# A change to a kernel

A Trainium2 kernel in raw Bass. Each change is traced through the code before it is run; then its result is given, and at the end why.

## The inputs

From the reference program:

~~~python
D_MODEL = 1024
BATCH = 1
SEQ = 256
DEPTH = 2
HEAD_DIM = 64
ROPE_THETA = 10000.0
NORM_EPS = 1e-6
N_MIXERS = 2
N_MOD = 6
A_Q_HEADS = D_MODEL // HEAD_DIM
A_KV_HEADS = A_Q_HEADS // 4
A_RADIUS = 128
B_GROUPS = ((128, 1), (512, 4), (2048, 16))
B_HEADS = D_MODEL // (2 * HEAD_DIM)
N_EXPERTS = 16
N_EXPERT_GROUPS = 4
TOP_K = 2
D_EXPERT = D_MODEL // 2
N_A_LAYERS = (DEPTH + 1) // 2
N_B_LAYERS = DEPTH // 2
kernel_name = 'hybrid_window_dilated_moe_encoder'
_drawn_inputs = setup_inputs
def setup_inputs(seed: int = 0) -> dict:
    key = jax.random.key(seed)
    ks = jax.random.split(key, 18)
    def nrm(k, shape, scale):
        return jax.random.normal(k, shape, jnp.float32) * scale
    x = nrm(ks[0], (BATCH, SEQ, D_MODEL), 1.0)
    c = nrm(ks[1], (BATCH, D_MODEL), 1.0)
    positions = jnp.arange(SEQ, dtype=jnp.int32)[None, :] + jax.random.randint(ks[2], (BATCH, 1), 0, 4096, dtype=jnp.int32)
    ada_w = nrm(ks[3], (DEPTH, D_MODEL, N_MOD * D_MODEL), 0.5 * D_MODEL ** -0.5)
    ada_b = nrm(ks[4], (DEPTH, N_MOD * D_MODEL), 0.02)
    norm_mix_g = 1.0 + nrm(ks[5], (DEPTH, D_MODEL), 0.05)
    norm_ffn_g = 1.0 + nrm(ks[6], (DEPTH, D_MODEL), 0.05)
    a_w_qkv = nrm(ks[7], (N_A_LAYERS, D_MODEL, (A_Q_HEADS + 2 * A_KV_HEADS) * HEAD_DIM), D_MODEL ** -0.5)
    a_w_o = nrm(ks[8], (N_A_LAYERS, A_Q_HEADS * HEAD_DIM, D_MODEL), (A_Q_HEADS * HEAD_DIM) ** -0.5)
    a_sink = nrm(ks[9], (N_A_LAYERS, A_Q_HEADS), 1.0)
    b_w_qkv = nrm(ks[10], (N_B_LAYERS, D_MODEL, len(B_GROUPS) * 3 * B_HEADS * HEAD_DIM), D_MODEL ** -0.5)
    b_w_o = nrm(ks[11], (N_B_LAYERS, B_HEADS * HEAD_DIM, D_MODEL), (B_HEADS * HEAD_DIM) ** -0.5)
    router_w = nrm(ks[12], (D_MODEL, N_EXPERTS), D_MODEL ** -0.5)
    router_bias = nrm(ks[13], (N_EXPERTS,), 0.01)
    exp_w_gate = nrm(ks[14], (DEPTH, N_EXPERTS, D_MODEL, D_EXPERT), D_MODEL ** -0.5)
    exp_w_up = nrm(ks[15], (DEPTH, N_EXPERTS, D_MODEL, D_EXPERT), D_MODEL ** -0.5)
    exp_w_down = nrm(ks[16], (DEPTH, N_EXPERTS, D_EXPERT, D_MODEL), D_EXPERT ** -0.5)
    final_norm_g = 1.0 + nrm(ks[17], (D_MODEL,), 0.05)
    return {'x': x, 'c': c, 'positions': positions, 'ada_w': ada_w, 'ada_b': ada_b,
            'norm_mix_g': norm_mix_g, 'norm_ffn_g': norm_ffn_g,
            'a_w_qkv': a_w_qkv, 'a_w_o': a_w_o, 'a_sink': a_sink,
            'b_w_qkv': b_w_qkv, 'b_w_o': b_w_o,
            'router_w': router_w, 'router_bias': router_bias,
            'exp_w_gate': exp_w_gate, 'exp_w_up': exp_w_up, 'exp_w_down': exp_w_down,
            'final_norm_g': final_norm_g}
def setup_inputs(seed=0):
    import zlib
    import numpy as np
    out = dict(_drawn_inputs(seed))
    spreads = {}
    factors = {'a_sink': 8.0}
    for name, (base, spread) in spreads.items():
        noise = np.random.default_rng([zlib.crc32(name.encode()), seed]).standard_normal(out[name].shape)
        drawn = base * np.exp(spread * noise) if base else spread * noise
        out[name] = __import__('jax').numpy.asarray(drawn.astype(out[name].dtype))
    for name, factor in factors.items():
        out[name] = (out[name] * factor).astype(out[name].dtype)
    return out
~~~

## The kernel

This version passes the check below. Parts that the changes do not touch are left out, as marked.

~~~python
from contextlib import ExitStack
import numpy as np
import concourse.bass as bass
from concourse import mybir
ALU = mybir.AluOpType
ACT = mybir.ActivationFunctionType
F32 = mybir.dt.float32
I32 = mybir.dt.int32
AX_X = mybir.AxisListType.X
P = 128
S, D = 256, 1024
NT = S // P
KD = D // P
HD = 64
HALF = HD // 2
A_HEADS, A_KV = 16, 4
B_HEADS, B_GRPS = 8, 3
E, GRP = 16, 4
F = 512
KF = F // P
C = 64
# ... lines 22 to 27 left out
SCALE = float(HD) ** -0.5
# ... lines 29 to 34 left out
IDENT, ONES, TRI, IOTA, INVF = 0, P, 2 * P, 3 * P, 3 * P + S
N_CONST = INVF + HALF
def token_of_row():
    t = np.arange(S).reshape(S // 16, 4, 4)
    return t.transpose(2, 1, 0).reshape(S)
def constants():
# ... lines 41 to 44 left out
    c[:, IOTA:IOTA + S] = np.arange(S)
    c[:, INVF:] = (10000.0 ** (-np.arange(0, HD, 2) / HD)).astype(np.float32)
# ... lines 47 to 50 left out
    own = np.stack([gap[:P, :P], gap[P:, P:]], 1)
# ... lines 52 to 56 left out
def plan_loads():
    order = [("ada", 0, 0, j) for j in range(4)]
    order += [("qkv", 0, j) for j in range(3)]
    order += [("ada", 0, 1, j) for j in range(4)] + [("ada", 0, 2, j) for j in range(4)]
# ... lines 61 to 68 stand in the diff
LOAD = {name: n for n, name in enumerate(ORDER)}
def plan_units():
    units = [(0, c, t, "kv" if c == 2 else "q") for c in range(3) for t in range(NT)]
    units += [(1, c, t, "qkv"[c % 3]) for c in range(9) for t in range(NT)]
    return units
UNITS = plan_units()
def plan_heads():
    return [(0, 0, h, False) for h in range(A_HEADS)] + \
           [(1, g, h, g > 0) for g in range(B_GRPS) for h in range(B_HEADS)]
HEADS = plan_heads()
RUNS = {(0, 0): (range(0, 6), range(0, 16)),
# ... lines 80 to 86 stand in the diff
GATHERS = PAIRS + 1
def ropes_before(u):
    return sum(k != "v" for _, _, _, k in UNITS[:u])
def v_copies_before(u):
    return sum("v" in k for _, _, _, k in UNITS[:u])
class Own:
    def __init__(self, eng, sem):
        self.eng, self.sem, self.n, self.turn = eng, sem, 0, 0
    def __call__(self, ins):
        self.n += 1
        ins.then_inc(self.sem, 1)
        self.eng.wait_ge(self.sem, self.turn + self.n)
def build(nc, x, c, positions, ada_w, ada_b, norm_mix_g, norm_ffn_g, a_w_qkv, a_w_o, a_sink, b_w_qkv,
          b_w_o, router_w, router_bias, exp_w_gate, exp_w_up, exp_w_down, final_norm_g, const, mask, out):
    ctx = ExitStack()
    with ctx:
# ... lines 103 to 110 left out
        hT = sb("hT", [P, KD, S])
# ... lines 112 to 116 left out
        yxg = sb("yxg", [P, 2 * D])
# ... lines 118 to 126 left out
        pwT = sb("pwT", [P, S])
        x_part = sb("x_part", [P, KD * C])
        x_xg = x_part[:, :].rearrange("p (k s) -> p k s", s=C)
        x_pwT = sb("x_pwT", [P, S])
# ... lines 131 to 148 left out
        blk = sb("blk", [P, 2, 2 * X_BLOCKS + 1], I32)
        ps = ctx.enter_context(nc.psum_tensor("ps", [P, 8, 512], F32))
        ident = cst[:, IDENT:IDENT + P]
        ones = cst[:, ONES:ONES + P]
# ... lines 153 to 161 stand in the diff
        STEPS = B_GRPS * B_HEADS
        nm = area(11776, STEPS * NT).rearrange("p (s t) -> p s t", t=NT)
        den = area(11824, STEPS * NT).rearrange("p (s t) -> p s t", t=NT)
        esk = area(11872, A_HEADS * NT).rearrange("p (s t) -> p s t", t=NT)
        mx = area(11904, NT)
        aw = area(11906, 3 * STEPS * NT).rearrange("p (j s t) -> p j s t", j=3, t=NT)
        rt = area(0, 320).rearrange("p (j n) -> p j n", j=10)
        rr = area(320, 128).rearrange("p (j n) -> p j n", j=4)
        xb = area(448, 144).rearrange("p (j n) -> p j n", j=6)
        xcmp = area(592, 2 * X_BLOCKS * E).rearrange("p (j n) -> p j n", j=2)
        xsum = area(816, 4 * X_BLOCKS).rearrange("p (j n) -> p j n", j=4)
        slot_raw = area(848, NT * E).rearrange("p (t e) -> p t e", e=E)
# ... lines 174 to 176 left out
        shift_row = x_part[:, 2 * KD * E + E:2 * KD * E + 2 * E]
        oA = o_all[:, 0:2048].rearrange("p (t n) -> p t n", t=NT)
        oB = o_all.rearrange("p (g t n) -> p g t n", g=B_GRPS, t=NT)
        xnf = xn[:, :, :, :].rearrange("p t k n -> p (t k n)")
# ... lines 181 to 186 stand in the diff
        junk = area(4096, 2048).rearrange("p (t n) -> p t n", t=NT)
        xT = hT
        x_gate, x_up, x_down = (area(SLOT * j, SLOT) for j in range(3))
        ang, turns, raw, k1, k2 = (area(7168 + 64 * j, 64) for j in range(5))
        ct = area(7488, 2 * KD).rearrange("p (j k) -> p j k", j=2)
# ... lines 192 to 200 left out
        xn_ready, xn_turned = sem("xn_ready"), sem("xn_turned")
        hT_dve, hT_act = sem("hT_dve"), sem("hT_act")
        x_turned, xT_act, xT_dve, shift_summed = sem("x_turned"), sem("xT_act"), sem("xT_dve"), sem("shift_summed")
        projected, rope_read, roped = sem("projected"), sem("rope_read"), sem("roped")
        v_copied, qk_turned, qk_copied = sem("v_copied"), sem("qk_turned"), sem("qk_copied")
        scored, masked, negmax, exped = sem("scored"), sem("masked"), sem("negmax"), sem("exped")
        sink_exped, p_turned, pT_copied = sem("sink_exped"), sem("p_turned"), sem("pT_copied")
        pv_done, o_copied = sem("pv_done"), sem("o_copied")
# ... lines 209 to 224 left out
        def slot_of(name):
            return ring[LOAD[name] % RING]
        def arrived(eng, name):
            n = LOAD[name]
            eng.wait_ge(landed[n % RING], 16 * (n // RING + 1))
        def last_use(name):
            kind, layer = name[0], name[1]
            if kind == "ada":
                return ada_read, 12 * layer + 4 * name[2] + name[3] + 1
            if kind == "qkv":
                return projected, 6 * layer + 2 * name[2] + 2
            if kind == "wo":
# ... lines 237 to 239 left out
        def source(name):
            kind, layer = name[0], name[1]
            if kind == "ada":
# ... lines 243 to 245 left out
            if kind == "qkv":
# ... lines 247 to 258 left out
        def as_chunks(t, n):
            return t[:, :].rearrange("p (k n) -> p k n", n=n)
        def rows_of(dram, q):
            return dram.rearrange("(a b c) d -> c b a d", a=S // 16, b=4, c=4)[q]
# ... lines 263 to 268 stand in the diff
            def load(name):
                n = LOAD[name]
                if n >= RING:
                    sp.wait_ge(*last_use(ORDER[n - RING]))
                t = slot_of(name)
                width = {"ada": 2048, "qkv": 512, "wo": D}[name[0]]
                sp.dma_start(as_chunks(t, width), source(name)).then_inc(landed[n % RING], 16)
            def load_experts(layer):
                base = LOAD[("moe", layer, 0)]
                def one_pair(i, first):
                    for j in range(6):
                        n = base + j
                        if first:
# ... lines 282 to 286 left out
                        sp.dma_start(as_chunks(ring[n % RING], D if j // 2 == 2 else F),
# ... lines 288 to 310 left out
        def _(act):
# ... lines 312 to 329 left out
            def rotary_tables():
                act.wait_ge(angles, 2)
                for t in range(NT):
                    cols = slice(t * HALF, (t + 1) * HALF)
                    act.activation(cos2[:, t, 0:HALF], ang[:, cols], ACT.Sin).then_inc(tables, 1)
                    act.activation(cos2[:, t, HALF:HD], ang[:, cols], ACT.Sin).then_inc(tables, 1)
                    act.activation(sin2[:, t, HALF:HD], turns[:, cols], ACT.Sin).then_inc(tables, 1)
# ... lines 337 to 350 left out
            def modulate(layer):
                act.wait_ge(mod_read, PIECES[layer, 0] + 1)
                for b in (1, 3):
                    act.wait_ge(xn_turned, 4 * layer + b + 1)
                    for k in (2 * b, 2 * b + 1):
                        act.activation(hT[:, k, :], ps[:, b, (k % 2) * S:(k % 2 + 1) * S], ACT.Identity,
                                       bias=colm[:, layer, 1, k:k + 1], scale=colm[:, layer, 0, k:k + 1])\
                           .then_inc(hT_act, 1)
            def norm_before_ffn(layer):
                n = 2 * layer + 1
                fetch_sqrt()
                for t in range(NT):
                    act.wait_ge(x_updated, 2 * n + t - 1)
                    act.activation(junk[:, t], xs[:, t], ACT.Square, accum_out=ss[:, t:t + 1]).then_inc(squared, 1)
                    if t == 0:
                        for b in range(2):
                            act.wait_ge(x_turned, 4 * layer + b + 1)
                            act.activation(xT[:, 4 * b:4 * b + 4, 0:P], ps[:, b, :].rearrange("p (k t) -> p k t", t=P),
# ... lines 369 to 408 stand in the diff
                    col = group * B_HEADS + h
                    if s - steps[0] in side:
                        side[s - steps[0]]()
# ... lines 412 to 426 stand in the diff
                for b in (range(4) if layer == 0 else range(2)):
                    if b % 2:
                        act.wait_ge(o_turned, (0, 4)[layer] + b + 1)
                        act.activation(oT[:, 2 * b:2 * b + 2, :], ps[:, b, :].rearrange("p (c t) -> p c t", t=S),
                                       ACT.Copy).then_inc(oT_act, 1)
            def experts(layer):
# ... lines 433 to 436 left out
                def pair(i, first):
# ... lines 438 to 440 left out
                    act.activation(aT[:, :, :].rearrange("p f s -> p (f s)"), ps[:, 2, :], ACT.Copy).then_inc(aT_ready, 1)
                    if not first:
                        act.wait_ge(scattered, i * 4 + 4 * q0)
                    for h in range(2):
                        act.wait_ge(down_done, i * 2 + (2 * q0 + h + 1))
                        act.activation(ye[:, 512 * h:512 * h + 512], ps[:, 4 + h, :], ACT.Copy).then_inc(y_copied, 1)
# ... lines 447 to 453 left out
            def extra_block():
# ... lines 455 to 457 left out
                act.activation(aT[:, :, 0:C], ps[:, 2, 0:KF * C].rearrange("p (f s) -> p f s", s=C), ACT.Copy)\
                   .then_inc(e_aT, 1)
                act.wait_ge(e_down, blocks)
                act.activation(x_ye[0:C, :], ps[0:C, 4, :], ACT.Copy)
                act.activation(x_ye[C:P, :], ps[C:P, 5, :], ACT.Copy).then_inc(e_y, 1)
                act.reg_add(blocks, blocks, 1)
# ... lines 464 to 480 stand in the diff
            norm_before_ffn(1)
            experts(1)
            act.wait_ge(a_turned, 2 * PAIRS)
            act.wait_ge(e_added, blocks)
# ... lines 485 to 488 left out
            act.activation(yacc[:, 1], yacc[:, 1], ACT.Copy, scale=rstd[:, 1:2]).then_inc(out_act, 1)
        @block.gpsimd
        def _(pool):
            blocks = pool.alloc_register("pool_blocks")
            pool.reg_mov(blocks, 1)
            for layer in range(2):
# ... lines 495 to 501 left out
                with pool.Fori(0, X_BLOCKS) as b:
                    with pool.If(blocks_here > b):
# ... lines 504 to 506 left out
                        for part, dst in enumerate((x_gate, x_up, x_down)):
# ... lines 508 to 510 left out
        def _(dve):
# ... lines 512 to 514 left out
            def sign(ins, s, value):
                ins.then_inc(s, 1)
                dve.wait_ge(s, value)
# ... lines 518 to 521 left out
            def rotary_angles():
# ... lines 523 to 527 left out
                for dst, lead in ((ang, 0.25), (turns, 0.0)):
# ... lines 529 to 535 left out
                    dve.tensor_scalar(dst, k2, -PI_SAFE, None, ALU.max).then_inc(angles, 1)
            def ada(layer, part, k):
# ... lines 538 to 552 left out
            def mod(layer, part):
                n = PIECES[layer, part]
                dve.wait_ge(mod_out, n + 1)
                if n == 0:
                    dve.wait_ge(s_misc, 144)
                b = ps[:, mod_bank(layer, part, 0), :]
                if part == 0:
                    own(dve.tensor_tensor(colt[:, :], b[:, KD:2 * KD], colb[:, layer, 1], ALU.add))
                    dve.tensor_tensor(colm[:, layer, 1], b[:, 0:KD], colb[:, layer, 0], ALU.add)
                    sign(dve.scalar_tensor_tensor(colm[:, layer, 0], colt[:, :], 1.0, colg[:, layer, 0], ALU.add,
                                                  ALU.mult), mod_read, n + 1)
                elif part == 1:
                    sign(dve.tensor_tensor(colm[:, layer, 3], b[:, 0:KD], colb[:, layer, 3], ALU.add), mod_read, n + 1)
                else:
                    own(dve.tensor_tensor(colt[:, :], b[:, 0:KD], colb[:, layer, 4], ALU.add))
                    sign(dve.scalar_tensor_tensor(colm[:, layer, 2], colt[:, :], 1.0, colg[:, layer, 1], ALU.add,
                                                  ALU.mult), mod_read, n + 1)
            def gate(layer, part):
                n = PIECES[layer, part]
                dve.wait_ge(s_bias, 16 * (2 * layer + part))
                for h in range(2):
                    dve.wait_ge(mod_out, n + 2 + h)
                    sign(dve.tensor_tensor(gate_b[:, 512 * h:512 * h + 512], ps[:, mod_bank(layer, part, 1 + h), :],
                                           bias_b[:, 512 * h:512 * h + 512], ALU.add), mod_read, n + 2 + h)
            def norm(n):
                dve.wait_ge(squared, 2 * n + 2)
                sign(dve.tensor_scalar(ss[:, :], ss[:, :], 1.0 / D, EPS, ALU.mult, ALU.add), var_ready, n + 1)
# ... lines 580 to 586 left out
            def modulate(layer):
                for b in (0, 2):
                    dve.wait_ge(xn_turned, 4 * layer + b + 1)
                    for k in (2 * b, 2 * b + 1):
                        dve.tensor_scalar(hT[:, k, :], ps[:, b, (k % 2) * S:(k % 2 + 1) * S],
# ... lines 592 to 606 stand in the diff
                b = ps[:, 6 + u % 2, 0:n]
                b3 = b.rearrange("p (h d) -> p h d", d=HD)
                r2 = rope2[:, 0:n].rearrange("p (h d) -> p h d", d=HD)
                dve.wait_ge(projected, u + 1)
                own(dve.tensor_tensor(rope1[:, 0:n].rearrange("p (h d) -> p h d", d=HD), b3,
                                      cos2[:, t].unsqueeze(1).to_broadcast([P, hn, HD]), ALU.mult))
                own(dve.tensor_tensor(r2[:, :, 0:HALF], b3[:, :, HALF:HD],
                                      sin2[:, t, 0:HALF].unsqueeze(1).to_broadcast([P, hn, HALF]), ALU.mult))
                sign(dve.tensor_tensor(r2[:, :, HALF:HD], b3[:, :, 0:HALF],
                                       sin2[:, t, HALF:HD].unsqueeze(1).to_broadcast([P, hn, HALF]), ALU.mult),
                     rope_read, r + 1)
                if r >= 2:
                    dve.wait_ge(qk_turned, r - 1)
                if kind == "kv":
                    dup = roped_sb[r % 2].rearrange("p (j two d) -> p j two d", two=2, d=HD)
                    a, bb = (z[:, 0:n].rearrange("p (j d) -> p j d", d=HD) for z in (rope1, rope2))
                    own(dve.tensor_tensor(dup[:, :, 0], a, bb, ALU.add))
                    sign(dve.tensor_tensor(dup[:, :, 1], a, bb, ALU.add), roped, r + 1)
                else:
                    sign(dve.tensor_tensor(roped_sb[r % 2], rope1, rope2, ALU.add), roped, r + 1)
            def take_o(s):
# ... lines 628 to 634 stand in the diff
                    own(dve.reciprocal(esk[:, h], den[:, h]))
                    dve.tensor_tensor(oA[:, :, HD * h:HD * h + HD], src,
# ... lines 637 to 661 stand in the diff
                    take_o(s)
            def mix_out(layer, side=()):
                mod(layer, 2)
                dve.tensor_tensor(rw_gain, rw[:, :, :], colm[:, layer, 2].unsqueeze(2).to_broadcast([P, KD, E]), ALU.mult)
                own(dve.tensor_tensor(rw_shift, rw[:, :, :], colm[:, layer, 3].unsqueeze(2).to_broadcast([P, KD, E]),
                                      ALU.mult))
                dve.reduce_sum(shift_sum, rw_shift.rearrange("p k e -> p e k"), AX_X).then_inc(shift_summed, 1)
                for b in (range(4) if layer == 0 else range(2)):
                    if b % 2 == 0:
                        dve.wait_ge(o_turned, (0, 4)[layer] + b + 1)
                        dve.tensor_copy(oT[:, 2 * b:2 * b + 2, :], ps[:, b, :].rearrange("p (c t) -> p c t", t=S))\
                           .then_inc(oT_dve, 1)
                for job in side:
                    job()
                for n in range(4):
# ... lines 677 to 682 left out
                    if h == 1:
                        sign(ins, x_updated, 4 * layer + t + 1)
# ... lines 685 to 739 left out
            def list_extra_blocks(layer):
                x1, x2, more, s1, s2, s3 = (xb[:, j, 8:8 + E] for j in range(6))
# ... lines 742 to 752 left out
                past, before = (xcmp[:, j].rearrange("p (b e) -> p b e", e=E) for j in range(2))
# ... lines 754 to 790 left out
            def experts(layer):
# ... lines 792 to 797 left out
                def pair(i, first):
# ... lines 799 to 809 left out
                    dve.tensor_copy(pwT[:, :], ps[:, 3, 0:S]).then_inc(pwT_ready, 1)
# ... lines 811 to 823 left out
            steps = dve.alloc_register("dve_steps")
            dve.reg_mov(blocks, 1)
            dve.reg_mov(steps, 0)
            def extra_block(layer, b):
                def link(ins):
                    ins.then_inc(e_dve, 1)
                    dve.reg_add(steps, steps, 1)
                    dve.wait_ge(e_dve, steps)
# ... lines 832 to 843 left out
                dve.tensor_copy(x_pwT[:, :], ps[:, 3, 0:S]).then_inc(e_xg, 1)
# ... lines 845 to 856 left out
            def ffn_out(layer):
# ... lines 858 to 862 left out
                for n in range(4):
# ... lines 864 to 871 left out
                    else:
                        sign(ins, x_updated, 4 * layer + t + 3)
            def ffn(layer):
                n = 2 * layer + 1
                for b in range(2):
                    dve.wait_ge(x_turned, 4 * layer + b + 3)
                    dve.tensor_copy(xT[:, 4 * b:4 * b + 4, P:S], ps[:, 2 + b, :].rearrange("p (k t) -> p k t", t=P))\
# ... lines 879 to 884 left out
            def ada_jobs(layer, part, *ks):
                return [lambda k=k: ada(layer, part, k) for k in ks]
            ada(0, 0, 0)
            ada(0, 0, 1)
# ... lines 889 to 891 left out
            for k in range(2, KD):
                ada(0, 0, k)
            mod(0, 0)
            modulate(0)
            dve.wait_ge(tables, 8)
            project(RUNS[0, 0][0], {2: ada_jobs(0, 1, 0, 1), 3: ada_jobs(0, 1, 2, 3), 4: ada_jobs(0, 1, 4, 5),
# ... lines 898 to 917 stand in the diff
            own(dve.tensor_tensor(z, grp(nm, 0), grp(nm, 1), ALU.min))
            own(dve.tensor_tensor(least, z, grp(nm, 2), ALU.min))
            for g in range(B_GRPS):
                ins = dve.tensor_tensor(grp(aw[:, 0], g), grp(nm, g), least, ALU.subtract)
                if g < 2:
                    own(ins)
            sign(ins, merge_in, 1)
# ... lines 925 to 929 left out
            for g in range(B_GRPS):
                own(dve.tensor_tensor(grp(aw[:, 2], g), grp(aw[:, 0], g), z, ALU.mult))
            dve.wait_ge(o_copied, len(HEADS))
            for g in range(B_GRPS):
                for t in range(NT):
                    o = oB[:, g, t].rearrange("p (h d) -> p h d", d=HD)
                    own(dve.tensor_tensor(o, o, grp(aw[:, 2], g)[:, :, t:t + 1].to_broadcast([P, B_HEADS, HD]), ALU.mult))
# ... lines 937 to 951 left out
        def _(pe):
            def mod(layer, part, piece):
                n = PIECES[layer, part]
                sums = acc_b if (layer, part) == (1, 0) else acc[:, :]
                b = ps[:, mod_bank(layer, part, piece), :]
                if piece == 0:
                    pe.wait_ge(ada_read, 12 * layer + 4 * part + 4)
                if n + piece >= 1 and (layer, part) != (1, 0) and (part, piece) != (2, 2):
                    pe.wait_ge(mod_read, n + piece)
                if piece == 0:
                    at = {0: 0, 1: D, 2: 0}[part]
                    for j in range(2 if part == 0 else 1):
                        v = sums[:, at + D * j:at + D * j + D].rearrange("p (n k) -> p n k", k=KD)
                        for k in range(KD):
                            ins = pe.matmul(b[:, KD * j + k:KD * j + k + 1], v[:, :, k], ones[:, 0:1], start=True, stop=True)
                else:
                    at = {1: 0, 2: D}[part] + 512 * (piece - 1)
                    ins = pe.matmul(b, ones, sums[:, at:at + 512], start=True, stop=True)
                ins.then_inc(mod_out, 1)
            def turn_xn(n):
                for b in range(4):
                    if b == 0:
                        pe.wait_ge(xn_ready, n + 1)
                    for k in (2 * b, 2 * b + 1):
                        for t in range(NT):
                            ins = pe.transpose(ps[:, b, (k % 2) * S + t * P:(k % 2) * S + (t + 1) * P], xn[:, t, k, :], ident)
                    ins.then_inc(xn_turned, 1)
            def turn_x(layer, t):
                pe.wait_ge(x_updated, 4 * layer + t + 1)
                x3 = xs[:, t].rearrange("p (n k) -> p n k", k=KD)
                for k in range(KD):
                    ins = pe.transpose(ps[:, 2 * t + k // 4, (k % 4) * P:(k % 4 + 1) * P], x3[:, :, k], ident)
                    if k % 4 == 3:
                        ins.then_inc(x_turned, 1)
            def router_products(t):
                for k in range(KD):
# ... lines 988 to 1056 stand in the diff
                        for kt in range(NT):
# ... lines 1058 to 1070 stand in the diff
                p_times_v(steps[-3])
                turn_p(steps[-1])
                p_times_v(steps[-2])
                p_times_v(steps[-1])
            def mix_out(layer):
                n_ch = (8, 4)[layer]
                mod(layer, 2, 0)
                o = oA if layer == 0 else oB[:, 0]
                if layer == 0:
                    pe.wait_ge(o_copied, A_HEADS)
                else:
                    pe.wait_ge(o_ready, 1)
                for b in range(n_ch // 2):
                    for ch in (2 * b, 2 * b + 1):
                        for t in range(NT):
                            ins = pe.transpose(ps[:, b, (ch % 2) * S + t * P:(ch % 2) * S + (t + 1) * P],
                                               o[:, t, P * ch:P * ch + P], ident)
# ... lines 1088 to 1090 left out
                for n in range(4):
# ... lines 1092 to 1095 left out
                    for ch in range(n_ch):
                        name = ("wo", layer, ch // 4)
# ... lines 1098 to 1191 left out
            def extra_block():
# ... lines 1193 to 1195 left out
                for t in range(NT):
                    ins = pe.transpose(ps[:, 3, t * P:(t + 1) * P], pw[:, t, :], ident)
# ... lines 1198 to 1203 left out
                for f in range(KF):
                    ins = pe.transpose(ps[:, 2, f * C:(f + 1) * C], sg[0:C, f * P:(f + 1) * P], ident[0:C, 0:C])
# ... lines 1206 to 1210 left out
                for n in range(4):
                    t, h = n // 2, n % 2
                    rows = slice(C * h, C * h + C)
                    ins = pe.matmul(ps[:, (6, 7, 0, 1)[n], :], x_pwT[rows, t * P:(t + 1) * P], x_ye[rows, :],
# ... lines 1215 to 1218 left out
            def mod_and_gate(layer, part):
                for piece in range(3):
                    mod(layer, part, piece)
            pe.wait_ge(s_const, 80)
            turn_xn(0)
# ... lines 1224 to 1243 stand in the diff
INPUTS = ["x", "c", "positions", "ada_w", "ada_b", "norm_mix_g", "norm_ffn_g", "a_w_qkv", "a_w_o", "a_sink",
          "b_w_qkv", "b_w_o", "router_w", "router_bias", "exp_w_gate", "exp_w_up", "exp_w_down", "final_norm_g"]
def kernel(**inputs):
    import concourse.bacc as bacc
# ... lines 1248 to 1252 left out
    args = [nc.dram_tensor(name, a.shape, mybir.dt.from_np(a.dtype), kind="ExternalInput").ap()
            for name, a in arrays.items()]
    args.append(nc.dram_tensor("out", (1, S, D), F32, kind="ExternalOutput").ap())
# ... lines 1256 to 1258 left out
~~~

## The check

Each version is built for the chip and then run in the instruction-level simulator with its race detector on. The run must end, and the outputs must be finite and agree with the reference within bounds. A version can fail by a data race, a semaphore race, a deadlock, NaN or inf, wrong values, a read of memory that it has not written, or a refusal by the build. The simulator fills memory that was never written with NaN and refuses most reads of bytes that still belong to an earlier tile.

## Change 1, to the kernel above

~~~diff
--- before.py
+++ after.py
@@ -61,8 +61,9 @@
     order += [("wo", 0, j) for j in range(2)] + [("ada", 1, 0, j) for j in range(4)]
     order += [("moe", 0, j) for j in range(3 * E)]
     order += [("qkv", 1, j) for j in range(3)] + [("ada", 1, 1, j) for j in range(4)]
-    order += [("qkv", 1, j) for j in range(3, 6)] + [("ada", 1, 2, j) for j in range(4)]
-    order += [("qkv", 1, j) for j in range(6, 9)] + [("wo", 1, 0)]
+    for j in range(3):
+        order += [("qkv", 1, 3 + j), ("ada", 1, 2, j)]
+    order += [("ada", 1, 2, 3)] + [("qkv", 1, j) for j in range(6, 9)] + [("wo", 1, 0)]
     order += [("moe", 1, j) for j in range(3 * E)]
     return order
 ORDER = plan_loads()
@@ -80,7 +81,9 @@
         (1, 0): (range(6, 12), range(16, 24)),
         (1, 1): (range(12, 18), range(24, 32)),
         (1, 2): (range(18, 24), range(32, 40))}
-RUNS_BEFORE = {6: 16, 12: 24, 18: 32}
+BETWEEN = {1: 0, 3: 1, 4: 2, 5: 3, 6: 4, 7: 5}
+def buffers(s):
+    return 3 if HEADS[s][0] == 0 else 2
 PIECES = {(layer, part): 7 * layer + (0, 1, 4)[part] for layer in range(2) for part in range(3)}
 def mod_bank(layer, part, piece):
     return {(0, 2, 1): 6, (1, 2, 1): 6, (1, 0, 0): 2}.get((layer, part, piece), 7)
@@ -153,9 +156,15 @@
         tri = cst[:, TRI:TRI + P]
         def area(at, n):
             return shared[:, at:at + n]
-        qT = area(0, 2048).rearrange("p (c t) -> p c t", t=S)
-        kT = area(2048, 1024).rearrange("p (c t) -> p c t", t=S)
-        vv = area(3072, 1024).rearrange("p (t n) -> p t n", t=NT)
+        qT_all = area(0, 2048).rearrange("p (c t) -> p c t", t=S)
+        kT_0 = area(2048, 1024).rearrange("p (c t) -> p c t", t=S)
+        vv_0 = area(3072, 1024).rearrange("p (t n) -> p t n", t=NT)
+        kT_1 = yxg[:, 0:1024].rearrange("p (c t) -> p c t", t=S)
+        vv_1 = yxg[:, 1024:2048].rearrange("p (t n) -> p t n", t=NT)
+        def qkv_of(layer, group):
+            if layer == 0:
+                return qT_all, kT_0, vv_0
+            return qT_all[:, 4 * (group % 2):4 * (group % 2) + 4, :], (kT_0, kT_1)[group % 2], (vv_0, vv_1)[group % 2]
         pT = [area(6144 + 512 * b, 512) for b in range(2)]
         o_all = area(7168, 3072)
         msk = area(10240, N_MASK)
@@ -181,6 +190,14 @@
         rope1, rope2 = xnf[:, 0:512], xnf[:, 512:1024]
         sm = [area(4096, 512), area(4608, 512), rope1]
         pr = [area(5120, 512), area(5632, 512), rope2]
+        def score_bank(s):
+            return ps[:, s % buffers(s), :]
+        def p_bank(s):
+            return ps[:, (3 if HEADS[s][0] == 0 else 2) + s % 2, :]
+        def o_bank(s):
+            return ps[:, 5 + s % 2 if HEADS[s][0] == 0 else 4, 0:NT * HD]
+        def qk_bank(u, r):
+            return ps[:, r % 2 if UNITS[u][0] == 0 else 5, :]
         roped_sb = [xnf[:, 1024 + 512 * b:1536 + 512 * b] for b in range(2)]
         oT = hT
         yacc = hT[:, :, :].rearrange("p k s -> p (k s)").rearrange("p (t n) -> p t n", t=NT)
@@ -263,6 +280,8 @@
         def extra_block_count(eng, layer):
             eng.wait_ge(counted, layer + 1)
             return eng.value_load(blk[0:1, layer, 2 * X_BLOCKS:2 * X_BLOCKS + 1], min_val=0, max_val=X_BLOCKS)
+        def units_between(group):
+            return {k: RUNS[1, group + 1][0][n] for k, n in BETWEEN.items()} if group < B_GRPS - 1 else {}
         block = ctx.enter_context(nc.Block())
         @block.sync
         def _(sp):
@@ -369,40 +388,45 @@
                                            ACT.Copy).then_inc(xT_act, 1)
                 act.wait_ge(var_ready, n + 1)
                 act.activation(std[:, :], ss[:, :], ACT.Sqrt).then_inc(std_ready, 1)
-            def project(units):
-                if units[0] > 0:
-                    act.wait_ge(pv_done, RUNS_BEFORE[units[0]])
-                for u in units:
-                    layer, chunk, t, kind = UNITS[u]
-                    if "v" in kind:
-                        act.wait_ge(projected, u + 1)
-                        if kind == "kv":
-                            act.wait_ge(rope_read, ropes_before(u) + 1)
-                            src, dst = ps[:, 6 + u % 2, 256:512], vv[:, t, 0:256]
-                        else:
-                            src, dst = ps[:, 6 + u % 2, :], vv[:, t, :]
-                        act.activation(dst, src, ACT.Copy).then_inc(v_copied, 1)
-                    if kind != "v":
-                        r = ropes_before(u)
-                        act.wait_ge(qk_turned, r + 1)
-                        if kind == "q":
-                            first = 4 * (chunk % 3) if layer == 0 else 0
-                            dst = qT[:, first:first + 4, t * P:(t + 1) * P]
-                        else:
-                            dst = kT[:, :, t * P:(t + 1) * P]
-                        act.activation(dst, ps[:, r % 2, :].rearrange("p (c t) -> p c t", t=P), ACT.Copy)\
-                           .then_inc(qk_copied, 1)
+            def copy_v(u):
+                layer, chunk, t, kind = UNITS[u]
+                vv = qkv_of(layer, chunk // 3)[2]
+                act.wait_ge(projected, u + 1)
+                if kind == "kv":
+                    act.wait_ge(rope_read, ropes_before(u) + 1)
+                    src, dst = ps[:, 6 + u % 2, 256:512], vv[:, t, 0:256]
+                else:
+                    src, dst = ps[:, 6 + u % 2, :], vv[:, t, :]
+                act.activation(dst, src, ACT.Copy).then_inc(v_copied, 1)
+            def copy_qk(u):
+                layer, chunk, t, kind = UNITS[u]
+                qT, kT, _ = qkv_of(layer, chunk // 3)
+                r = ropes_before(u)
+                act.wait_ge(qk_turned, r + 1)
+                if kind == "q":
+                    first = 4 * chunk if layer == 0 else 0
+                    dst = qT[:, first:first + 4, t * P:(t + 1) * P]
+                else:
+                    dst = kT[:, :, t * P:(t + 1) * P]
+                act.activation(dst, qk_bank(u, r).rearrange("p (c t) -> p c t", t=P), ACT.Copy).then_inc(qk_copied, 1)
+            def unit(u):
+                if "v" in UNITS[u][3]:
+                    copy_v(u)
+                if u % 6 and UNITS[u - 1][3] != "v":
+                    copy_qk(u - 1)
+                if u % 6 == 5 and UNITS[u][3] != "v":
+                    copy_qk(u)
             def copy_pT(s):
                 narrow = HEADS[s][3]
                 act.wait_ge(p_turned, s + 1)
                 if s >= 2:
                     act.wait_ge(pv_done, s - 1)
                 n = S if narrow else 2 * S
-                act.activation(pT[s % 2][:, 0:n], ps[:, 3 + s % 2, 0:n], ACT.Copy).then_inc(pT_copied, 1)
+                act.activation(pT[s % 2][:, 0:n], p_bank(s)[:, 0:n], ACT.Copy).then_inc(pT_copied, 1)
             def next_gate_bias(layer):
                 act.wait_ge(mod_read, PIECES[layer, 1] + 3)
                 gate_bias(layer, 5)
-            def heads(steps, side):
+            def heads(steps, between, side):
                 for s in steps:
                     layer, group, h, narrow = HEADS[s]
                     width = P if narrow else S
@@ -412,15 +436,18 @@
                     if s >= steps[0] + 2:
                         copy_pT(s - 2)
                     act.wait_ge(negmax, s + 1)
+                    m = s % buffers(s)
                     if s >= 3:
-                        act.wait_ge(p_turned, s - 2)
+                        act.wait_ge(p_turned, s + 1 - buffers(s))
                     for t in range(NT):
-                        act.activation(pr[s % 3][:, t * width:(t + 1) * width], sm[s % 3][:, t * width:(t + 1) * width],
+                        act.activation(pr[m][:, t * width:(t + 1) * width], sm[m][:, t * width:(t + 1) * width],
                                        ACT.Exp, bias=nm[:, col, t:t + 1], accum_out=den[:, col, t:t + 1])\
                            .then_inc(exped, 1)
                     if layer == 0:
                         act.activation(esk[:, h, :], nm[:, col, :], ACT.Exp, bias=sink[:, h:h + 1])\
                            .then_inc(sink_exped, 1)
+                    if s - steps[0] in between:
+                        unit(between[s - steps[0]])
                 copy_pT(steps[-2])
                 copy_pT(steps[-1])
             def copy_oT(layer):
@@ -464,17 +491,19 @@
             norm(0)
             rotary_tables()
             modulate(0)
-            project(RUNS[0, 0][0])
-            heads(RUNS[0, 0][1], {4: lambda: next_gate_bias(0)})
+            for u in RUNS[0, 0][0]:
+                unit(u)
+            heads(RUNS[0, 0][1], {}, {4: lambda: next_gate_bias(0)})
             copy_oT(0)
             norm_before_ffn(0)
             experts(0)
             norm(2)
             gate_bias(1, 2)
             modulate(1)
+            for u in RUNS[1, 0][0]:
+                unit(u)
             for g in range(B_GRPS):
-                project(RUNS[1, g][0])
-                heads(RUNS[1, g][1], {4: lambda: next_gate_bias(1)} if g == 1 else {})
+                heads(RUNS[1, g][1], units_between(g), {4: lambda: next_gate_bias(1)} if g == 0 else {})
             act.wait_ge(merge_in, 1)
             act.activation(aw[:, 0], aw[:, 0], ACT.Exp, scale=-1.0).then_inc(merge_exped, 1)
             copy_oT(1)
@@ -592,15 +621,16 @@
                                           colm[:, layer, 0, k:k + 1], colm[:, layer, 1, k:k + 1],
                                           ALU.mult, ALU.add).then_inc(hT_dve, 1)
             def project(units, side):
-                if units[0] in (0, 6):
-                    dve.wait_ge(xn_turned, 4 if units[0] == 0 else 8)
                 for u in units:
-                    layer, chunk, t, kind = UNITS[u]
-                    if kind != "v":
-                        rope(u, chunk, t, kind)
+                    rope(u)
                     for job in side.get(u - units[0], ()):
                         job()
-            def rope(u, chunk, t, kind):
+            def rope(u):
+                layer, chunk, t, kind = UNITS[u]
+                if kind == "v":
+                    return
+                if u in (0, 6):
+                    dve.wait_ge(xn_turned, 4 if u == 0 else 8)
                 r = ropes_before(u)
                 n = 256 if kind == "kv" else 512
                 hn = n // HD
@@ -628,7 +658,7 @@
                 layer, group, h, narrow = HEADS[s]
                 dve.wait_ge(exped, 2 * s + 2)
                 dve.wait_ge(pv_done, s + 1)
-                src = ps[:, 5 + s % 2, 0:NT * HD].rearrange("p (t d) -> p t d", d=HD)
+                src = o_bank(s).rearrange("p (t d) -> p t d", d=HD)
                 if layer == 0:
                     dve.wait_ge(sink_exped, h + 1)
                     own(dve.tensor_tensor(den[:, h], den[:, h], esk[:, h], ALU.add))
@@ -637,25 +667,30 @@
                                       esk[:, h].unsqueeze(2).to_broadcast([P, NT, HD]), ALU.mult).then_inc(o_copied, 1)
                 else:
                     dve.tensor_copy(oB[:, group, :, HD * h:HD * h + HD], src).then_inc(o_copied, 1)
-            def heads(steps, side):
+            def heads(steps, between, side):
                 for s in steps:
                     layer, group, h, narrow = HEADS[s]
                     width = P if narrow else S
                     col = group * B_HEADS + h
                     m = (M_A if layer == 0 else (M_B0, M_B1, M_B2)[group])
+                    if layer == 1 and s - steps[0] >= 4:
+                        take_o(s - 4)
                     dve.wait_ge((s_mask, s_mask_again)[layer], 16)
                     dve.wait_ge(scored, s + 1)
+                    sm_s = sm[s % buffers(s)]
                     if s >= 3:
-                        dve.wait_ge(exped, 2 * (s - 2))
-                    sign(dve.scalar_tensor_tensor(sm[s % 3][:, 0:2 * width], ps[:, s % 3, 0:2 * width], SCALE,
+                        dve.wait_ge(exped, 2 * (s + 1 - buffers(s)))
+                    sign(dve.scalar_tensor_tensor(sm_s[:, 0:2 * width], score_bank(s)[:, 0:2 * width], SCALE,
                                                   msk[:, m:m + 2 * width], ALU.mult, ALU.add), masked, s + 1)
-                    own(dve.reduce_max(mx[:, :], sm[s % 3][:, 0:2 * width].rearrange("p (t n) -> p t n", t=NT), AX_X))
+                    own(dve.reduce_max(mx[:, :], sm_s[:, 0:2 * width].rearrange("p (t n) -> p t n", t=NT), AX_X))
                     if layer == 0:
                         dve.tensor_scalar(nm[:, col], mx[:, :], sink[:, h:h + 1], -1.0, ALU.max, ALU.mult).then_inc(negmax, 1)
                     else:
                         dve.tensor_scalar(nm[:, col], mx[:, :], -1.0, None, ALU.mult).then_inc(negmax, 1)
-                    if s - steps[0] >= 4:
+                    if layer == 0 and s - steps[0] >= 4:
                         take_o(s - 4)
+                    if s - steps[0] in between:
+                        rope(between[s - steps[0]])
                     for job in side.get(s - steps[0], ()):
                         job()
                 for s in steps[-4:]:
@@ -898,20 +933,17 @@
                                     5: ada_jobs(0, 1, 6, 7)})
             side = {1: [lambda: mod(0, 1), lambda: gate(0, 1)]}
             side.update({4 + k: ada_jobs(0, 2, k) for k in range(KD)})
-            heads(RUNS[0, 0][1], side)
+            heads(RUNS[0, 0][1], {}, side)
             mix_out(0, ada_jobs(1, 0, *range(KD)))
             ffn(0)
             norm(2)
             normalize().then_inc(xn_ready, 1)
             modulate(1)
+            project(RUNS[1, 0][0], {n + 1: ada_jobs(1, 1, 2 * n, 2 * n + 1) for n in range(4)})
+            mod(1, 1)
+            gate(1, 1)
             for g in range(B_GRPS):
-                if g == 1:
-                    mod(1, 1)
-                    gate(1, 1)
-                more = g < 2
-                project(RUNS[1, g][0], {3: ada_jobs(1, g + 1, 0, 1), 4: ada_jobs(1, g + 1, 2, 3),
-                                        5: ada_jobs(1, g + 1, 4, 5)} if more else {})
-                heads(RUNS[1, g][1], {1: ada_jobs(1, g + 1, 6), 3: ada_jobs(1, g + 1, 7)} if more else {})
+                heads(RUNS[1, g][1], units_between(g), {n: ada_jobs(1, 2, n) for n in range(KD)} if g == 0 else {})
             def grp(v, g):
                 return v[:, g * B_HEADS:(g + 1) * B_HEADS, :]
             least, z = aw[:, 1, 0:B_HEADS], aw[:, 1, B_HEADS:2 * B_HEADS]
@@ -988,69 +1020,72 @@
                     ins = pe.matmul(ps[:, 4, t * E:(t + 1) * E], xT[:, k, t * P:(t + 1) * P], rw_gain[:, k, :], start=k == 0,
                                     stop=k == KD - 1)
                 return ins
-            def project(units):
-                def turn(u):
-                    if UNITS[u][3] == "v":
-                        return
-                    r = ropes_before(u)
-                    pe.wait_ge(roped, r + 1)
-                    if r >= 2:
-                        pe.wait_ge(qk_copied, r - 1)
-                    for m in range(4):
-                        ins = pe.transpose(ps[:, r % 2, m * P:(m + 1) * P], roped_sb[r % 2][:, m * P:(m + 1) * P], ident)
-                    ins.then_inc(qk_turned, 1)
-                if units[0] > 0:
-                    pe.wait_ge(o_copied, RUNS_BEFORE[units[0]])
-                for u in units:
-                    layer, chunk, t, kind = UNITS[u]
-                    name = ("qkv", layer, chunk)
-                    if t == 0:
-                        arrived(pe, name)
-                    if u >= 2:
-                        pe.wait_ge(rope_read, ropes_before(u - 1))
-                        if v_copies_before(u - 1):
-                            pe.wait_ge(v_copied, v_copies_before(u - 1))
-                    w = as_chunks(slot_of(name), 512)
-                    for k in range(KD):
-                        ins = pe.matmul(ps[:, 6 + u % 2, :], hT[:, k, t * P:(t + 1) * P], w[:, k, :], start=k == 0,
-                                        stop=k == KD - 1)
-                    ins.then_inc(projected, 1)
-                    if u > units[0]:
-                        turn(u - 1)
-                turn(units[-1])
-                pe.wait_ge(qk_copied, ropes_before(units[-1] + 1))
-                pe.wait_ge(v_copied, v_copies_before(units[-1] + 1))
+            def turn(u):
+                if UNITS[u][3] == "v":
+                    return
+                r = ropes_before(u)
+                pe.wait_ge(roped, r + 1)
+                before = 2 if UNITS[u][0] == 0 else 1
+                if r >= before:
+                    pe.wait_ge(qk_copied, r + 1 - before)
+                for m in range(4):
+                    ins = pe.transpose(qk_bank(u, r)[:, m * P:(m + 1) * P], roped_sb[r % 2][:, m * P:(m + 1) * P], ident)
+                ins.then_inc(qk_turned, 1)
+            def unit(u):
+                layer, chunk, t, kind = UNITS[u]
+                name = ("qkv", layer, chunk)
+                if t == 0:
+                    arrived(pe, name)
+                if u >= 2:
+                    pe.wait_ge(rope_read, ropes_before(u - 1))
+                    if v_copies_before(u - 1):
+                        pe.wait_ge(v_copied, v_copies_before(u - 1))
+                w = as_chunks(slot_of(name), 512)
+                for k in range(KD):
+                    ins = pe.matmul(ps[:, 6 + u % 2, :], hT[:, k, t * P:(t + 1) * P], w[:, k, :], start=k == 0,
+                                    stop=k == KD - 1)
+                ins.then_inc(projected, 1)
+                if u % 6:
+                    turn(u - 1)
+                if u % 6 == 5:
+                    turn(u)
             def score(s):
                 layer, group, h, narrow = HEADS[s]
+                qT, kT, _ = qkv_of(layer, group)
                 rows = slice(HD * (h % 2), HD * (h % 2) + HD)
                 kc = h // 4 if layer == 0 else h // 2
+                if h == 0:
+                    last = RUNS[layer, group][0][-1]
+                    pe.wait_ge(qk_copied, ropes_before(last + 1))
+                    pe.wait_ge(v_copied, v_copies_before(last + 1))
                 if s >= 3:
-                    pe.wait_ge(masked, s - 2)
+                    pe.wait_ge(masked, s + 1 - buffers(s))
                 for t in range(NT):
                     q = qT[rows, h // 2, t * P:(t + 1) * P]
-                    if narrow:
-                        ins = pe.matmul(ps[:, s % 3, t * P:(t + 1) * P], q, kT[rows, kc, t * P:(t + 1) * P], start=True, stop=True)
-                    else:
-                        ins = pe.matmul(ps[:, s % 3, t * S:(t + 1) * S], q, kT[rows, kc, :], start=True, stop=True)
+                    keys = kT[rows, kc, t * P:(t + 1) * P] if narrow else kT[rows, kc, :]
+                    n = P if narrow else S
+                    ins = pe.matmul(score_bank(s)[:, t * n:(t + 1) * n], q, keys, start=True, stop=True)
                 ins.then_inc(scored, 1)
             def turn_p(s):
                 narrow = HEADS[s][3]
                 pe.wait_ge(exped, 2 * s + 2)
                 if s >= 2:
                     pe.wait_ge(pT_copied, s - 1)
+                probs = pr[s % buffers(s)]
                 for t in range(NT):
                     for kt in range(1 if narrow else NT):
-                        src = pr[s % 3][:, t * P:(t + 1) * P] if narrow else pr[s % 3][:, t * S + kt * P:t * S + (kt + 1) * P]
-                        ins = pe.transpose(ps[:, 3 + s % 2, kt * S + t * P:kt * S + (t + 1) * P], src, ident)
+                        src = probs[:, t * P:(t + 1) * P] if narrow else probs[:, t * S + kt * P:t * S + (kt + 1) * P]
+                        ins = pe.transpose(p_bank(s)[:, kt * S + t * P:kt * S + (t + 1) * P], src, ident)
                 ins.then_inc(p_turned, 1)
             def p_times_v(s):
                 layer, group, h, narrow = HEADS[s]
+                vv = qkv_of(layer, group)[2]
                 vc = HD * (h // 4 if layer == 0 else h)
                 pe.wait_ge(pT_copied, s + 1)
                 if s >= 2:
-                    pe.wait_ge(o_copied, s - 1)
+                    pe.wait_ge(o_copied, s - 1 if layer == 0 else s)
                 for t in range(NT):
-                    o = ps[:, 5 + s % 2, t * HD:(t + 1) * HD]
+                    o = o_bank(s)[:, t * HD:(t + 1) * HD]
                     if narrow:
                         ins = pe.matmul(o, pT[s % 2][:, t * P:(t + 1) * P], vv[:, t, vc:vc + HD], start=True, stop=True)
                     else:
@@ -1058,13 +1093,15 @@
                             ins = pe.matmul(o, pT[s % 2][:, kt * S + t * P:kt * S + (t + 1) * P], vv[:, kt, vc:vc + HD],
                                             start=kt == 0, stop=kt == NT - 1)
                 ins.then_inc(pv_done, 1)
-            def heads(steps, side):
+            def heads(steps, between, side):
                 for s in steps:
                     score(s)
                     if s >= steps[0] + 2:
                         turn_p(s - 2)
                     if s >= steps[0] + 3:
                         p_times_v(s - 3)
+                    if s - steps[0] in between:
+                        unit(between[s - steps[0]])
                     if s - steps[0] in side:
                         side[s - steps[0]]()
                 turn_p(steps[-2])
@@ -1224,20 +1261,23 @@
             mod(0, 0, 0)
             pe.wait_ge(hT_dve, 4)
             pe.wait_ge(hT_act, 4)
-            project(RUNS[0, 0][0])
-            heads(RUNS[0, 0][1], {1: lambda: mod_and_gate(0, 1)})
+            for u in RUNS[0, 0][0]:
+                unit(u)
+            heads(RUNS[0, 0][1], {}, {1: lambda: mod_and_gate(0, 1)})
             mix_out(0)
             route(0)
             experts(0)
             turn_xn(1)
             pe.wait_ge(hT_dve, 8)
             pe.wait_ge(hT_act, 8)
+            for u in RUNS[1, 0][0]:
+                unit(u)
+            pe.wait_ge(v_copied, v_copies_before(RUNS[1, 0][0][-1] + 1))
+            mod_and_gate(1, 1)
             for g in range(B_GRPS):
-                if g == 1:
-                    mod_and_gate(1, 1)
+                heads(RUNS[1, g][1], units_between(g), {})
+                if g == 0:
                     pe.wait_ge(mod_read, PIECES[1, 1] + 3)
-                project(RUNS[1, g][0])
-                heads(RUNS[1, g][1], {})
             mix_out(1)
             route(1)
             experts(1)
~~~

### Trace

1. Hunks in order.
   - `plan_loads` interleaves qkv 3..5 with ada(1,2).
   - `BETWEEN` and `buffers` are new: 3 score/prob buffers in layer 0, 2 in layer 1.
   - `kT_1`, `vv_1` go into `yxg`, and `qT_all` is split in halves.
   - Layer 1 banks become scores 0-1, P 2-3, O 4, qk turn 5, projection 6-7.
   - `units_between` is new.
   - ACT `project` becomes `copy_v`/`copy_qk`/`unit`, and ACT `heads` gets `between`.
   - DVE `rope(u)` is self-contained, and layer 1 `take_o` moves ahead of the mask.
   - mod/gate(1,1) move before group 0, and ada(1,2) goes into group 0.
   - PE changes correspondingly: the end-of-project waits move into `score` at h==0.

2. Load order. Relative indices: qkv0-2 = 0-2, ada(1,1) = 3-6, qkv3 = 7, ada(1,2,0) = 8, qkv4 = 9, ada 10, qkv5 = 11, ada 12-13, qkv6-8 = 14-16, wo 17. `RING` is in an unprinted line, so 6 is tried. Load 8 needs qkv2 used (`projected` 12), true before the heads. Load 9 needs ada(1,1,0), read during the projection. Load 13 needs qkv3, used by units 12 and 13 at relative steps 1 and 3, while DVE wants it at step 6. Load 15 needs qkv4, used at step 5, and is wanted in group 1. With 4 or 5 slots the chain also runs forward: with 4, ada(1,1,3) needs `projected` 12, and units 10 and 11 wait, apart from their own earlier load, only on earlier ropes and ACT copies. No cycle.

3. Score and prob buffers, layer 1. `score(s)` waits `masked >= s-1`, so step s-2 has left bank s%2. DVE waits `exped >= 2*(s-1)`, so both exps of s-2 have read `sm[s%2]`. ACT waits `p_turned >= s-1`, so `pr[s%2]` is free. At s=16 these are 15, 30 and 15. For layer 0, s+1-3 gives the old s-2. `rope1`/`rope2` double as `sm[2]`/`pr[2]`; with modulus 2 they are never touched in layer 1, so a rope inside heads destroys nothing.

4. Single O bank 4. Does PE overwrite it before DVE reads? `p_times_v` waits `o_copied >= s`, meaning heads 0..s-1 are taken. At relative step 3, `p_times_v(16)` needs 16, all of layer 0. At step 4, `p_times_v(17)` needs 17: DVE performs `take_o(16)` first thing in step 4, itself needing `pv_done` 17 from PE's step 3. At step 7, `p_times_v(20)` needs `take_o(19)`, at the head of DVE step 7. In the tail, `p_times_v(21)` needs `take_o(20)`, the first of `steps[-4:]`. Group 1's `p_times_v(24)` needs 24, reached by that tail. The move ahead of the mask is what keeps this live: DVE's later `rope` waits for a unit that PE issues after `p_times_v`.

5. Single turn bank 5. `turn` waits `qk_copied >= r` in layer 1; `copy_qk` waits `qk_turned >= r+1`. These alternate. The first is r=6, waiting for 6 layer-0 copies. `roped_sb[r%2]` is guarded by `qk_turned >= r-1`. Older content of bank 5 comes from experts(0), whose results precede the x update, the norm and `turn_xn(1)`.

6. Units inside group 0 (12..17: q q k k v v at steps 1,3,4,5,6,7).
   - Step 1: PE `unit(12)` into bank 6, DVE `rope(12)`; ACT copies nothing.
   - Step 3: PE `unit(13)` then `turn(12)`, roped since step 1. ACT `copy_qk(12)` follows.
   - Step 6: `unit(16)`, `turn(15)`, roped in step 5. ACT `copy_v(16)` then `copy_qk(15)`, with PE signalling in that order.
   - Step 7: `unit(17)` and `copy_v(17)`; unit 16 is v and is skipped.

   All six of 12..17 are copied before ACT's tail. For layer 0, `u % 6 == 5` copies and turns unit 5 (kv), so six ropes are complete.

7. Cross waits in such a step. ACT in `copy_qk(12)` waits for PE's step 3, which first wants `exped` for head 17 (ACT step 1) and `pT_copied` 17 (ACT step 2). PE's `turn(12)` wants only DVE step 1. At step 7, ACT waits for `projected` 18 before the tail `copy_pT`, and PE issues unit 17 before `turn_p(22)`. No wait points forward.

8. Banks 6/7 against mod(1,1). `mod_bank(1,1,*)` is 7, last used by unit 11, a v unit. PE waits `v_copied` through unit 11 first, and unit 11 already waited for every rope. Unit 13 rewrites bank 7 at step 3, while the explicit `mod_read` wait comes only after group 0. Is the second gate piece read by then? DVE's `gate` ends in `sign`, a completion wait, before its heads. `score(18)` waits `masked >= 17`, issued after that gate. Since unit 13 follows `score(18)` on PE, the order holds. Unit 12 uses bank 6 and waits `v_copied` through unit 10.

9. `acc`. ada(1,2,0) at step 0 rewrites it. `gate` waited `mod_out` n+3, so PE's three products are complete. PIECES[1,1] is 8, and PE's waits for 8, 9, 10 are met in turn by DVE. ACT's `next_gate_bias(1)` waits `mod_read` 11, so `bias_b` has been read.

10. q/k/v reuse. Group 2 writes `qT_all` chunks 0-3, `kT_0`, `vv_0` during group 1, over group 0's operands. ACT's writes follow `qk_turned` or `projected` increments issued on PE after `p_times_v(23)`. The Trainium skill's TensorE page states matmuls complete in program order, so the old reads are done. Reads of new data are closed by the h==0 waits in `score`: 18 for group 1 as unit index, 24 for group 2.

11. `yxg`. kT_1 is 4*256 and vv_1 is 2*512 columns, filling exactly 2048. ACT writes both halves in full before group 1 reads them. Layer-0 expert use ended before x was updated. Layer-1 expert use follows the merge and mix_out. Whether another view lies in `yxg` is in lines left out; no printed line shows one live during the heads.

12. `hT` is read by units during heads; `oT` and `yacc` alias it but are written only in mix_out or later. `xn` is overwritten by rope(6) only after `xn_turned` 8, now inside `rope`. `score` and the q/k row slices keep equal partitions.

13. PE's moved waits in layer 0: `score(0)` waits `qk_copied` 6 before overwriting bank 0, and later scores follow it in PE order, so banks 0 and 1 are safe.

14. Forecast: no fault found. The riskiest new accesses are unit 13 into bank 7, closed by `pe.wait_ge(masked, s + 1 - buffers(s))` behind the gate, and the one O bank, closed by the `o_copied >= s` wait. The remaining doubt is hidden aliases of `yxg`. A pass is expected.

Verdict before the run: it passes the check (chance of passing: 87 in 100).

### Result

The version passed the check.

## Why change 1 passed

A near version failed with a data race:

~~~text
PsumBankConflict: PSUM bank conflict (core 0): DVE READ(ps) and the earlier PE WRITE(ps) both use PSUM bank 4, partitions 0-31, and nothing orders them: the earlier instruction is PE instruction #1134 and engine DVE is only synchronized with PE instructions through #1126.
Prior Instruction I-3781 :  PE Matmult out=[dt.float32@ps_set+2240:[[4096, 128], [1, 64]]] in=[dt.float32@shared_set+3648:[[12288, 128], [1, 64]], dt.float32@shared_set+7040:[[12288, 128], [1, 128]]] start_tensor_calc=False stop_tensor_calc=True tile_size=(128, 128) tile_position=(0, 0)  update:S[pv_done]++1
[cut]
~~~

From that version to this one:

~~~diff
--- before.py
+++ after.py
@@ -196,7 +196,5 @@
             return ps[:, (3 if HEADS[s][0] == 0 else 2) + s % 2, :]
         def o_bank(s):
-            if HEADS[s][0] == 0:
-                return ps[:, 5 + s % 2, 0:NT * HD]
-            return ps[:, 4, NT * HD * (s % 2):NT * HD * (s % 2 + 1)]
+            return ps[:, 5 + s % 2 if HEADS[s][0] == 0 else 4, 0:NT * HD]
         def qk_bank(u, r):
             return ps[:, r % 2 if UNITS[u][0] == 0 else 5, :]
@@ -676,4 +674,6 @@
                     col = group * B_HEADS + h
                     m = (M_A if layer == 0 else (M_B0, M_B1, M_B2)[group])
+                    if layer == 1 and s - steps[0] >= 4:
+                        take_o(s - 4)
                     dve.wait_ge((s_mask, s_mask_again)[layer], 16)
                     dve.wait_ge(scored, s + 1)
@@ -688,5 +688,5 @@
                     else:
                         dve.tensor_scalar(nm[:, col], mx[:, :], -1.0, None, ALU.mult).then_inc(negmax, 1)
-                    if s - steps[0] >= 4:
+                    if layer == 0 and s - steps[0] >= 4:
                         take_o(s - 4)
                     if s - steps[0] in between:
@@ -1084,5 +1084,5 @@
                 pe.wait_ge(pT_copied, s + 1)
                 if s >= 2:
-                    pe.wait_ge(o_copied, s - 1)
+                    pe.wait_ge(o_copied, s - 1 if layer == 0 else s)
                 for t in range(NT):
                     o = o_bank(s)[:, t * HD:(t + 1) * HD]
~~~

In layer 1 every head's output product goes to PSUM bank 4: `o_bank` gives `5 + s % 2 if HEADS[s][0] == 0 else 4`. One bank holds either PE's write or DVE's read, so the two must alternate. `dve.wait_ge(pv_done, s + 1)` orders each read behind its product. `pe.wait_ge(o_copied, s - 1 if layer == 0 else s)` holds the next product until the previous head has been copied out.

The near version put odd and even heads in separate columns of bank 4 and waited only for `s - 1`. The message's write at `ps_set+2240` is 4*512 + 128 + 64, the odd heads' columns with t = 1. Its operands, `shared_set+3648` (`vv_0`, second key tile, column 64) and `+7040` (`pT[1]`, offset 384), fit the last product of head 17. The DVE read is likely `take_o(16)`. `o_copied` 16 let head 17 start without it. The gap from #1126 to #1134 is 8 PE instructions, which fits four transposes and four products after `score(20)`.

The deciding rule is in the message and on the Trainium skill's PSUM page: two engines on one bank and 32-partition quadrant must be ordered, even at disjoint columns. The page says a collision on the chip raises an error and can corrupt data. In layer 0, banks 5 and 6 alternate, so `s - 1` is enough.

The trace in hindsight. The forecast was right. Step 4 decided it, and its counts hold: `p_times_v(17)` needs 17, `p_times_v(20)` needs 20, `p_times_v(21)` needs 21.

One sentence there is false: "The move ahead of the mask is what keeps this live". The old place also stood before `rope`, and needed only `scored` s+1 and `exped` 2(s-1). PE issues `score(s)` and `turn_p(s - 2)` before `p_times_v(s - 3)`, so the printed waits form no cycle there either (not run). The move makes the copy earlier; the longer wait gives the order.

Step 2 tried ring sizes because `RING` is left out; step 11 left other `yxg` views open; step 5 inferred the end of bank 5's older use. The pass settles these for the simulator.

To carry over. When a change puts two alternating PSUM outputs into one bank, even in separate columns, check that the writer waits for the immediately preceding read, and that the reader can reach that read before it needs anything the writer issues later.
